# A change to a kernel

A Trainium2 kernel in raw Bass. Each change is traced through the code before it is run; then its result is given, and at the end why.

## The inputs

From the reference program:

~~~python
D_MODEL = 2048
BATCH = 1
SEQ = 256
DEPTH = 1
HEAD_DIM = 64
MIX_WIDTH = D_MODEL
SWA_WIDTH = 3 * MIX_WIDTH // 8
SWA_HEADS = SWA_WIDTH // HEAD_DIM
SWA_KV_HEADS = SWA_HEADS // 3
SWA_GROUP = SWA_HEADS // SWA_KV_HEADS
WINDOW = 128
SWA_BLOCK = 128
REL_BUCKETS = 32
REL_MAX_DIST = 128
GLA_WIDTH = 3 * MIX_WIDTH // 8
GLA_HEADS = 4
GLA_DV = GLA_WIDTH // GLA_HEADS
GLA_DK = GLA_DV // 2
GLA_LOWRANK = 16
GLA_CHUNK = 64
GATE_NORMALIZER = 16.0
GATE_LOG_MIN = -1.0
SB_WIDTH = MIX_WIDTH - SWA_WIDTH - GLA_WIDTH
SB_HEADS = SB_WIDTH // HEAD_DIM
SB_BLOCK = 128
D_FF = 4 * D_MODEL
RMS_EPS = 1e-6
NEG_INF = -1e30
PROJ_SIZES = (
    SWA_WIDTH, SWA_KV_HEADS * HEAD_DIM, SWA_KV_HEADS * HEAD_DIM,
    GLA_HEADS * GLA_DK, GLA_HEADS * GLA_DK, GLA_WIDTH, GLA_WIDTH, GLA_LOWRANK,
    SB_WIDTH, SB_WIDTH, SB_WIDTH,
)
PROJ_WIDTH = sum(PROJ_SIZES)
HEAD_DIM_2 = 128
N_Q_HEADS = 8
N_KV_HEADS = 2
GQA_GROUP = N_Q_HEADS // N_KV_HEADS
ATTN_WIDTH = N_Q_HEADS * HEAD_DIM_2
def setup_inputs(seed=0):
    out = dict(first_inputs(seed))
    for name, value in second_inputs(seed + 1).items():
        if name != "x":
            out[name + "_2"] = value
    return out
def setup_inputs(seed=0):
    import zlib
    import numpy as np
    out = dict(_drawn_inputs(seed))
    spreads = {}
    factors = {'swa_sinks': 4.109,
     'gla_gate_b': 4.218,
     'gla_norm': 3.739,
     'sb_out_norm': 2.838,
     'rel_bias_table_2': 8.0,
     'b_ada_2': 2.762,
     'pre_norm_g_2': 8.0,
     'post_norm_g_2': 8.0,
     'attn_sink_2': 8.0,
     'pool_scale_2': 8.0,
     'b_merge_2': 39.248,
     'swa_out_norm': 2.961}
    for name, (base, spread) in spreads.items():
        noise = np.random.default_rng([zlib.crc32(name.encode()), seed]).standard_normal(out[name].shape)
        drawn = base * np.exp(spread * noise) if base else spread * noise
        out[name] = __import__('jax').numpy.asarray(drawn.astype(out[name].dtype))
    for name, factor in factors.items():
        out[name] = (out[name] * factor).astype(out[name].dtype)
    return out
~~~

## The kernel

This version passes the check below. Parts that the changes do not touch are left out, as marked.

~~~python
import math
from contextlib import ExitStack
import numpy as np
import concourse.bass as bass
from concourse import mybir
from concourse.alu_op_type import AluOpType as ALU
P = 128
D_MODEL = 2048
TOK = 256
NT = TOK // P
KC = D_MODEL // P
NW = 512
D_FF = 4 * D_MODEL
EPS = 1e-6
NEG = -1e30
HD = 64
SWA_HEADS, SWA_KV, SWA_GROUP, SWA_W = 12, 4, 3, 768
GLA_HEADS, GLA_DK, GLA_DV, GLA_RANK, GLA_CHUNK = 4, 96, 192, 16, 64
SB_HEADS, SB_W = 8, 512
Q_HEADS2, KV_HEADS2, HD2 = 8, 2, 128
POOL_SIZES = (2, 4, 8, 16)
PGW = 256
BUCKETS = 32
WINDOW = 128
TAB = 512
BUCKET_ROWS = BUCKETS + 1
RAW, SPLIT, AHEAD = 8, 4, 3
SUB = 2
WARM_UP = (2, 3, 4)
ADA_W = 3 * D_MODEL // 4
V_MIX, V_MLP, V_PRE, V_GAIN, V_C, V_POOL, V_FIN, V_MER, V_COLS = 0, 16, 32, 48, 64, 80, 88, 104, 136
C_ID, C_TRI, C_REV, C_SUFFIX, C_STRICT, C_NEG, C_ONES, C_CHUNK = range(8)
def constants():
    a, b = np.arange(P)[:, None], np.arange(P)[None, :]
    same = (a // GLA_CHUNK) == (b // GLA_CHUNK)
    chunk = np.zeros((P, P))
    chunk[:, 0], chunk[:, 1] = np.arange(P) < GLA_CHUNK, np.arange(P) >= GLA_CHUNK
    mats = [a == b, (a <= b) & same, (a > b) & same, a >= b, a < b,
            np.where(a < b, 0.0, NEG), np.ones((P, P)), chunk]
    mats = np.stack([np.asarray(m, np.float32) for m in mats], 1)
    def buckets(n, exact, span):
        f = np.float32
        ratio = np.log(np.maximum(n, 1).astype(f) / f(exact)).astype(f) / f(math.log(WINDOW / exact))
        large = exact + (ratio * f(span - exact)).astype(np.int32)
        return np.where(n < exact, n, np.minimum(large, span - 1))
    dist = np.arange(TAB) - (TOK - 1)
    one = np.zeros((2, BUCKET_ROWS, TAB), np.float32)
    causal = np.where((dist >= 0) & (dist < WINDOW), buckets(np.maximum(dist, 0), BUCKETS // 2, BUCKETS), BUCKETS)
    half = BUCKETS // 2
    both = np.where(-dist > 0, half, 0) + buckets(np.abs(dist), half // 2, half)
    both = np.where(np.abs(dist) <= WINDOW, both, BUCKETS)
    one[0, causal, np.arange(TAB)] = 1.0
    one[1, both, np.arange(TAB)] = 1.0
    one = np.ascontiguousarray(one.transpose(1, 0, 2))
    pool = np.zeros((TOK, len(POOL_SIZES), TOK), np.float32)
    for g, w in enumerate(POOL_SIZES):
        for t in range(TOK):
            lo, hi = max(t - w // 2, 0), min(t + w // 2, TOK)
            pool[lo:hi, g, t] = np.float32(1.0) / np.float32(hi - lo)
            pool[t, g, t] -= 1.0
    return mats, one, pool
SWA_END = SWA_W + 2 * SWA_KV * HD
BLR_AT = SWA_END + 2 * GLA_HEADS * GLA_DK + 2 * GLA_HEADS * GLA_DV
SB_AT = BLR_AT + GLA_RANK
TAIL_AT = SWA_END + 4 * NW
ALL = tuple(range(KC // SUB))
IN_COLS = [(0, NW), (NW, NW), (2 * NW, SWA_END - 2 * NW),
# ... lines 68 to 72 left out
def straight_subs():
    def block(w, col, n, pairs, lhs, bank, first=True, last=True, turned=0):
        return [(w, P * SUB * p, col, n, lhs, SUB * p, bank, first and k == 0, last and k == len(pairs) - 1, turned)
                for k, p in enumerate(pairs)]
    first = []
    for b, (col, n) in enumerate(IN_COLS):
        first += block("w_in", col, n, ALL, "X", b % 2)
    swa_sb, gla = (0, 1, 2, 6, 7), (3, 4, 5)
    first += block("w_out", 0, NW, swa_sb, "X", 1, last=False)
    first += block("w_out", NW, NW, swa_sb, "X", 0, last=False)
    first += block("w_out", 0, NW, gla, "X", 1, first=False)
    first += block("w_out", NW, NW, gla, "X", 0, first=False)
    first += block("w_out", 2 * NW, NW, ALL, "X", 1)
    first += block("w_out", 3 * NW, NW, ALL, "X", 0)
    third = []
    for b, (col, n) in enumerate(IN2_COLS):
        third += block("w_in_2", col, n, ALL, "Y", (b + 1) % 2, turned=IN2_TURNED[b])
    fifth = []
    for n in range(4):
        fifth += block("w_out_2", n * NW, NW, ALL, "M", n % 2)
    return {"P1": first, "P3": third, "P5": fifth}
STRAIGHT = straight_subs()
QUARTERS = 4
MLP_SUBS, MERGE_SUBS = 8 * len(ALL), 3 * len(ALL)
PHASE = {}
_at = 0
for _name, _n, _turns in (("P1", len(STRAIGHT["P1"]), None), ("P2", MLP_SUBS, QUARTERS),
# ... lines 100 to 103 left out
SUBS = _at
OUT_AT = 8 * len(IN_COLS)
STAGES = []
def stage(phase, slot, name, P=0, A=0, D=0, G=0):
    STAGES.append((phase, slot, name, dict(P=P, A=A, D=D, G=G)))
# ... lines 109 to 119 left out
for _g, _s in enumerate((24, 30, 36)):
# ... lines 121 to 170 left out
for _n, _s in enumerate((100, 103, 111, 119)):
    stage("P1", _s, f"out{_n}", D=2)
    stage("P1", min(_s + 2, 119), f"res_T{_n}", P=2, A=2, D=2)
    stage("P1", min(_s + 2, 119), f"out_sq{_n}", A=2)
    if _n == 1:
        stage("P1", _s + 3, "ada_zero", G=1)
for _j in range(4):
    stage("P2", 8 * _j + 7, f"up{_j}", A=1, D=1)
    stage("P2", 8 * _j + 8, f"hid{_j}", A=1, D=1)
stage("P2", 34, "mlp_rms", D=3)
for _n in range(4):
    stage("P2", 39 + 8 * _n, f"down{_n}", A=4, D=4)
stage("P2", 63, "ada_sum", P=1)
stage("P2", 63, "ada_put", A=1)
stage("P3", -1, "mod", P=1, D=1)
stage("P3", -1, "fin_stat", D=3, G=1)
stage("P3", -1, "h2_T0", P=4, A=4, D=12)
stage("P3", 0, "h2_scale", D=4)
for _k in range(4):
    stage("P3", 2 + _k, f"h2_T{_k + 1}", P=1, A=1, D=2)
stage("P3", 7, "inb0", A=1)
stage("P3", 8, "gate_row", D=1)
stage("P3", 10, "x_fin0", D=1)
stage("P3", 12, "x_fin1", D=1)
stage("P3", 15, "inb1", A=1)
for _g, _s in enumerate((17, 24, 31, 38)):
# ... lines 197 to 219 left out
for _n in range(4):
# ... lines 221 to 225 left out
    for phase, (_, _, turns) in PHASE.items():
# ... lines 227 to 238 left out
BASE, TURN, BY_SLOT = counts()
assert [s[:2] for s in STAGES] == sorted([s[:2] for s in STAGES]), "stages in the order of their slots"
def step(e, name, k, turn=None):
    phase, before_, steps = BASE[name]
    assert 0 <= k <= steps[e], (e, name, k)
    n = before_[e] + k
    return n if turn is None else turn * TURN[phase][e] + n
def done(e, name, turn=None):
    return step(e, name, BASE[name][2][e], turn)
def program(nc, t, out):
    f32, f32r = mybir.dt.float32, mybir.dt.float32r
    ACT = mybir.ActivationFunctionType
    AX = mybir.AxisListType
    ctx = ExitStack()
    with ctx:
        def sem(name):
            return ctx.enter_context(nc.semaphore(name))
        KB = 1024
        base = (nc.sbuf_base + 31) // 32 * 32
        room = nc.sbuf_usable_end - base
        ctx.enter_context(nc.sbuf_tensor("fence", [P, room // 4 - 16], f32))
        def put(name, at, shape, dt=f32):
            size = (4 * int(np.prod(shape[1:])) + 31) // 32 * 32
            assert at + size <= room - 64, (name, at, size, room)
            return nc.alloc_sbuf_tensor_at(name, shape, dt, offset=base + at), at + size
        raw, at = put("raw", 0, [P, RAW, SUB, NW])
        w_hi, at = put("w_hi", at, [P, SPLIT, SUB, NW], f32r)
        w_lo, at = put("w_lo", at, [P, SPLIT, SUB, NW], f32r)
        x, at = put("x_res", at, [P, NT, D_MODEL])
        X_AT = at
        x_hi, at = put("X_hi", at, [P, KC, TOK], f32r)
        x_lo, at = put("X_lo", at, [P, KC, TOK], f32r)
        mats, at = put("mats", at, [P, 8, P])
        vecs, at = put("vecs_sb", at, [P, V_COLS])
        stat, at = put("stat", at, [P, 96])
        small, at = put("small", at, [P, 96])
        half, at = put("minus_half", at, [P, 8])
        cs, at = put("c_silu", at, [P, KC])
        ada_v, at = put("ada_v", at, [P, 2, KC])
        pre_g, at = put("pre_gain", at, [P, KC])
        sinks, at = put("sinks", at, [P, SWA_HEADS + Q_HEADS2])
        nsinks, at = put("nsinks", at, [P, SWA_HEADS + Q_HEADS2])
        AR = at
        Y_AT = (room - 64 - 32 * KB) // 32 * 32
        y_hi, _ = put("Y_hi", Y_AT, [P, KC, TOK], f32r)
        y_lo, _ = put("Y_lo", Y_AT + 16 * KB, [P, KC, TOK], f32r)
        swa, at = put("swa", AR, [P, NT, SWA_END])
        sbp, at = put("sbp", at, [P, NT, 3 * SB_W])
        gla, at = put("gla", at, [P, NT, SB_AT - SWA_END])
        M1_AT = at
        bias1, at = put("bias1", M1_AT, [P, SWA_HEADS, TOK])
        HT_AT = at
        heads_T, at = put("heads_T", HT_AT, [HD, 16, TOK])
        PR_AT = at
        probs, at = put("probs", PR_AT, [P, 1536])
        probs_T, at = put("probs_T", at, [P, 1536])
        soft, at = put("soft", at, [P, 1536])
        assert at <= room - 64, (at, room)
        onehot, _ = put("onehot_sb", PR_AT, [BUCKET_ROWS, 2, TAB])
        rel, _ = put("rel_sb", PR_AT + 4 * KB, [BUCKET_ROWS, SWA_HEADS + Q_HEADS2])
        tab, _ = put("tab_sb", PR_AT + 8 * KB, [SWA_HEADS, 2, TAB])
        GW = GLA_HEADS * GLA_DK
        GV = GLA_HEADS * GLA_DV
        lg, at = put("log_gate", M1_AT, [P, NT, GW])
        e_dec, at = put("e_dec", at, [P, NT, GW])
        e_inv, at = put("e_inv", at, [P, NT, GW])
        e_end, at = put("e_end", at, [P, NT, GW])
        assert at <= HT_AT
        qd_T, at = put("qd_T", HT_AT, [GLA_DK, NT, GLA_HEADS, P])
        ki_T, at = put("ki_T", at, [GLA_DK, NT, GLA_HEADS, P])
        sc_T, at = put("sc_T", at, [P, NT, GLA_HEADS, P])
        blr_T, at = put("blr_T", at, [GLA_RANK + 1, TOK])
        gw, at = put("gw_sb", at, [GLA_RANK + 1, GW])
        dec, at = put("decay", at, [GLA_DK, GLA_HEADS, 2 * NT])
        assert at <= PR_AT
        state, at = put("state", PR_AT, [GLA_DK, 3, GLA_HEADS, GLA_DV])
        k_inv, at = put("k_inv", PR_AT + 9 * KB, [P, NT, GW])
        ada_w, at = put("ada_w", AR, [P, 2, ADA_W])
        hid, at = put("hid", at, [P, NT, NW])
        x_nf, at = put("x_nf", at, [P, NT, NW])
        norm_f, at = put("norm_f", at, [P, D_MODEL])
        mod, _ = put("mod_rows", at, [2 * KC, P])
        acc, at = put("ada_acc", at + 6 * KB, [P, QUARTERS * ADA_W])
        row, at = put("gate_row", at - 4 * D_MODEL, [P, D_MODEL])
        assert at <= Y_AT, (at, Y_AT)
        y_n, _ = put("y_n", X_AT, [P, NT, D_MODEL])
        tmp_T, _ = put("tmp_T", X_AT + 16 * KB, [P, 4, NW])
# ... lines 326 to 332 left out
        ya, at = put("ya", AR, [P, Q_HEADS2, TOK])
        v2, at = put("v2", at, [P, NT, KV_HEADS2 * P])
        probs2_T, at = put("probs2_T", AR + 12 * KB, [P, 4, 2, P])
        ga, at = put("ga", at, [P, 8, TOK])
        yp, _ = put("yp", at, [P, 8, TOK])
        u, at = put("u", at, [P, NT, 1024])
        post, _ = put("post_gain", at, [P, D_MODEL])
        gp, at = put("gp", at, [P, 8, TOK])
        pool_m, at = put("pool_m", at, [P, NT, 4, TOK])
        sig, _ = put("sig", AR, [P, 2, 4, TOK])
        m_hi, at = put("M_hi", AR + 16 * KB, [P, KC, TOK], f32r)
        m_lo, at = put("M_lo", at, [P, KC, TOK], f32r)
        o_sb, _ = put("o_sb", AR, [P, NT, D_MODEL])
        sq, _ = put("sq", X_AT, [P, NT, NW])
        G = ctx.enter_context(nc.psum_tensor("G", [P, 2, NT, NW], f32))
        S = ctx.enter_context(nc.psum_tensor("S", [P, 4, NW], f32))
        mod_row = nc.dram_tensor("mod_scratch", (2 * D_MODEL,), f32, kind="Internal").ap()
        scratch = nc.dram_tensor("bias_scratch", (SWA_HEADS + Q_HEADS2, TAB), f32, kind="Internal").ap()
        ident = mats[:, C_ID, :]
        OPER = {"X": (x_hi, x_lo), "Y": (y_hi, y_lo), "M": (m_hi, m_lo)}
# ... lines 353 to 356 left out
        pe_side, act_side, dve_side, pool_side = (sem(n) for n in ("pe_side", "act_side", "dve_side", "pool_side"))
        SIDE = dict(P=pe_side, A=act_side, D=dve_side, G=pool_side)
        x_in = [sem(f"x_in{k}") for k in range(4)]
        ident_in, vecs_in, mod_out, mod_in = (sem(n) for n in ("ident_in", "vecs_in", "mod_out", "mod_in"))
        const_in, gate_w_in, table_in, tab_out, bias1_in, bias2_in = (sem(n) for n in (
            "const_in", "gate_w_in", "table_in", "tab_out", "bias1_in", "bias2_in"))
        bada_in, norm_f_in, post_in, pool_in, grp_in = (sem(n) for n in (
            "bada_in", "norm_f_in", "post_in", "pool_in", "grp_in"))
        ada_in = [sem(f"ada_in{k}") for k in range(2)]
        ada_free = sem("ada_free")
        c_ready, setup = sem("c_ready"), sem("setup")
        out_done = sem("out_done")
        zeros_ready = sem("zeros_ready")
        def enter(eng, name, turn=None):
            phase, before_, _ = BASE[name]
            for e in "PADG":
                if before_[e]:
                    n = before_[e]
                    eng.wait_ge(SIDE[e], n if turn is None else turn * TURN[phase][e] + n)
# ... lines 376 to 394 left out
        def count(s, loop, k=0):
            return s + k if loop is None else loop[0] * loop[1] + s + k
        def x_chunks(name):
            k = int(name[-1])
            return list(range(4 * k, 4 * k + 4))
        def mix_chunks(name):
            return {"0": [0, 1, 2, 3, 4, 5, 12, 13], "1": [14, 15], "2": list(range(6, 12))}[name[-1]]
        def last_chunks(name):
            k = int(name[-1])
            return list(range(8)) if k == 0 else [2 * k + 6, 2 * k + 7]
        def chunked(tile):
            return tile[:, :, :].rearrange("p a (c q) -> p (a c) q", q=TOK)
        block = ctx.enter_context(nc.Block())
        def width(s):
            a0, n0, _ = PHASE["P1"]
            return STRAIGHT["P1"][s][3] if s < a0 + n0 else NW
        @block.sync
        def _(sp):
            def load(s, loop, w, row0, col, n):
                if s >= RAW:
                    sp.wait_ge(lo_ready, count(s, loop, 1 - RAW))
                k = s % RAW
                sp.dma_start(raw[:, k, :, 0:n], w[row0:row0 + P * SUB, col].rearrange("(c p) n -> p c n", p=P)
                             ).then_inc(raw_in[k], 16)
            def load_dyn(s, loop, w, row0, col):
                sp.wait_ge(lo_ready, count(s, loop, 1 - RAW))
                k = s % RAW
                sp.dma_start(raw[:, k, :, :], w[row0, col].rearrange("(c p) n -> p c n", p=P)
                             ).then_inc(raw_in[k], 16)
            def load_x(k):
                sp.dma_start(x[:, :, NW * k:NW * (k + 1)], t["x"][:, NW * k:NW * (k + 1)]
                             .rearrange("(t p) n -> p t n", p=P)).then_inc(x_in[k], 16)
            def straight(phase):
                at0 = PHASE[phase][0]
                for s, (w, row0, col, n, *_r) in enumerate(STRAIGHT[phase]):
                    if phase == "P1" and s in (1, 3, 5):
                        load_x((s + 1) // 2)
                    load(at0 + s, None, t[w], row0, slice(col, col + n), n)
            sp.dma_start(mats[:, C_ID, :], t["mats"][:, C_ID, :]).then_inc(ident_in, 16)
            load_x(0)
            sp.dma_start(vecs[:, :], t["vecs"]).then_inc(vecs_in, 16)
            straight("P1")
            at0, n, turns = PHASE["P2"]
            with sp.Fori(0, turns) as i:
                for s in range(n):
# ... lines 440 to 443 left out
                    else:
                        load_dyn(at0 + s, (i, n), t["w_mlp_out"], bass.ds(i * D_MODEL + P * SUB * p, P * SUB),
                                 slice(NW * (b - 4), NW * (b - 3)))
                    if s % 4 == 3:
                        v = s // 4
                        sp.wait_ge(ada_free, i * 32 + 2 * v + 2)
                        sp.dma_start(ada_w[:, v % 2, :], t["w_ada_2"][P * v:P * (v + 1), bass.ds(i * ADA_W, ADA_W)]).then_inc(ada_in[v % 2], 16)
            straight("P3")
            at0, n, turns = PHASE["P4"]
# ... lines 453 to 460 left out
            for k in range(8):
                sp.wait_ge(dve_side, step("D", "fin", k + 1))
                tt, c = k % 2, slice(NW * (k // 2), NW * (k // 2 + 1))
                sp.dma_start(out[P * tt:P * (tt + 1), c], o_sb[:, tt, c]).then_inc(out_done, 16)
            sp.wait_ge(out_done, 128)
        @block.tensor
        def _(pe):
            def swap(out_, in_):
                return nc.tensor.transpose(out_, in_, ident)
# ... lines 470 to 499 left out
            def warm_up(n):
                for _ in range(n):
                    nc.tensor.matmul(S[:, 3, :], soft[:, 0:P], soft[:, 0:NW], start=True, stop=True)
            waits = {}
            def need(phase, s, e, value):
                waits.setdefault((phase, s), []).append((SIDE[e], value))
# ... lines 506 to 577 left out
            def turn_chunks(name, src, chunks, i=None, gain=None):
                enter(pe, name.replace("res_T", "out"), i)
                for k in range(len(chunks) // 2):
                    if name.startswith("res_T"):
                        pe.wait_ge(dve_side, step("D", name.replace("res_T", "out"), k + 1))
                    if k >= 4:
                        pe.wait_ge(act_side, step("A", name, k - 3, i))
                        pe.wait_ge(dve_side, step("D", name, k - 3, i))
                    if name == "h2_T0":
                        pe.wait_ge(dve_side, step("D", name, k + 1))
                    for c in range(2):
                        f = src(chunks[2 * k + c])
                        for tt in range(NT):
                            ins = swap(S[:, k % 4, TOK * c + P * tt:TOK * c + P * (tt + 1)], f(tt))
                    ins.then_inc(pe_side, 1)
            def cols(tile, at=0):
                return lambda c: (lambda tt: tile[:, tt, P * (c - at):P * (c - at + 1)])
            def stages(name, i):
                if not BASE[name][2]["P"]:
                    return
                if name.startswith("x_T"):
                    pe.wait_ge(ident_in, 16)
                    pe.wait_ge(x_in[int(name[-1])], 16)
                    turn_chunks(name, cols(x), x_chunks(name))
# ... lines 602 to 611 left out
                if name.startswith("h2_T"):
                    return turn_chunks(name, cols(y_n), last_chunks(name))
                if name == "mod":
                    pe.wait_ge(mod_in, 16)
                    pe.wait_ge(dve_side, step("D", "down2", 2, QUARTERS - 1))
                    nc.tensor.transpose(G[:, 1, 0, 0:2 * KC], mod[:, :], mats[0:2 * KC, C_ID, 0:2 * KC]).then_inc(pe_side, 1)
                    for _ in range(WARM_UP[2]):
                        nc.tensor.matmul(G[:, 1, 1, :], mats[:, C_ONES, :], norm_f[:, 0:NW], start=True, stop=True)
                    return
                enter(pe, "up0" if name == "ada_sum" else name, i)
                if name == "bias_tab":
                    pe.wait_ge(table_in, 48)
                    nc.tensor.matmul(S[0:SWA_HEADS, 0, :], rel[:, 0:SWA_HEADS], onehot[:, 0, :], start=True, stop=True)
                    nc.tensor.matmul(S[0:Q_HEADS2, 1, :], rel[:, SWA_HEADS:], onehot[:, 1, :],
                                     start=True, stop=True).then_inc(pe_side, 1)
                elif name[:5] in ("swa_T", "sb_T0", "sb_T1"):
                    src, h0 = (swa, 8 * int(name[-1])) if name[0:3] == "swa" else (sbp, 8 * int(name[-1]))
# ... lines 629 to 748 left out
                                ins = nc.tensor.matmul(S[r, b_, c_], qd_T[:, tt, h, r], state[:, n - 1, h, :],
                                                       start=False, stop=True, skip_group_check=True)
                    ins.then_inc(pe_side, 1)
                elif name == "ada_sum":
                    pe.wait_ge(ada_free, i * 32 + 4 + 32)
                    for k in range(3):
                        a = i * ADA_W + NW * k
                        ins = nc.tensor.matmul(S[:, k, :], mats[:, C_ONES, :], acc[:, bass.ds(a, NW)],
                                               start=True, stop=True)
                    ins.then_inc(pe_side, 1)
                elif name[:5] == "win_L":
                    g = int(name[-1])
                    tt, h0 = g % 2, 4 * (g // 2)
# ... lines 762 to 800 left out
        def _(act):
            def main(s, loop, slot, *_r):
                k = s % RAW
                n = width(s)
                v = 16 * (s // RAW + 1)
                act.wait_ge(raw_in[k], v if loop is None else loop[0] * (16 * loop[1] // RAW) + v)
                if s >= SPLIT:
                    act.wait_ge(used, count(s, loop, 1 - SPLIT))
                nc.scalar.activation(w_hi[:, s % SPLIT, :, 0:n], raw[:, k, :, 0:n], ACT.Copy).then_inc(hi_ready, 1)
            def halves(name, dst, chunks, i=None, gain=None):
                enter(act, name, i)
                if name == "x_T0":
                    act.wait_ge(vecs_in, 16)
                for k in range(len(chunks) // 2):
                    act.wait_ge(pe_side, step("P", name, k + 1, i))
                    c = chunks[2 * k]
                    if name in ("mix_T0", "mix_T1"):
                        act.wait_ge(used, OUT_AT - len(ALL) + c // SUB + 1)
                    src = S[:, k % 4, :].rearrange("p (c q) -> p c q", c=2)
                    if gain is None:
                        nc.scalar.activation(dst[:, c:c + 2, :], src, ACT.Copy).then_inc(act_side, 1)
                    else:
                        for d in range(2):
                            ins = nc.scalar.activation(dst[:, c + d, :], src[:, d, :], ACT.Copy,
                                                       scale=vecs[:, gain + c + d:gain + c + d + 1])
                        ins.then_inc(act_side, 1)
            def mean_square(name, tile, n, col):
                flat = S[:, :, :].rearrange("p a b -> p (a b)")
                for tt in range(NT):
                    if tt:
                        act.wait_ge(act_side, step("A", name, tt))
                    nc.scalar.activation(flat[:, 0:n], tile(tt), ACT.Square, scale=n ** -0.5,
                                         accum_out=stat[:, col + tt:col + tt + 1]).then_inc(act_side, 1)
            def stages(name, i):
# ... lines 835 to 964 left out
                elif name[:2] == "up":
                    b = int(name[2:])
                    act.wait_ge(used, count(PHASE["P2"][0], (i, MLP_SUBS), 8 * (b + 1)))
                    nc.scalar.activation(hid[:, :, :], G[:, (b + 1) % 2, :, :], ACT.Relu).then_inc(act_side, 1)
                elif name[:3] == "hid":
                    b = int(name[3:])
                    nc.scalar.activation(x_hi[:, 4 * b:4 * b + 4, :], chunked(hid), ACT.Copy).then_inc(act_side, 1)
                elif name == "ada_put":
                    act.wait_ge(pe_side, done("P", "ada_sum", i))
                    nc.scalar.activation(acc[:, bass.ds(i * ADA_W, ADA_W)], S[:, 0:3, :].rearrange("p a b -> p (a b)"),
                                         ACT.Copy).then_inc(act_side, 1)
                elif name[:4] == "down":
                    n = int(name[4:])
                    for k in range(4):
# ... lines 979 to 1035 left out
        def _(dve):
            def main(s, loop, slot, phase=None, i=None, local=None):
                k, n = s % RAW, width(s)
                dve.wait_ge(hi_ready, count(s, loop, 1))
                nc.vector.tensor_tensor(w_lo[:, s % SPLIT, :, 0:n], raw[:, k, :, 0:n], w_hi[:, s % SPLIT, :, 0:n],
                                        ALU.subtract).then_inc(lo_ready, 1)
                if phase == "P2" and local % 2 == 0:
                    v, hf = local // 4, (local // 2) % 2
                    if local == 0:
                        dve.wait_ge(bada_in, 16)
                    if hf == 0:
                        dve.wait_ge(ada_in[v % 2], i * 128 + 16 * (v // 2 + 1))
                    dve.wait_ge(ada_free, i * 32 + 2 * v + hf + 3)
                    wide_ = ADA_W // 2
                    a = acc[:, bass.ds(i * ADA_W + wide_ * hf, wide_)]
                    nc.vector.scalar_tensor_tensor(a, ada_w[:, v % 2, wide_ * hf:wide_ * (hf + 1)], cs[:, v:v + 1], a,
                                                   ALU.mult, ALU.add).then_inc(ada_free, 1)
            def halves(name, hi, lo, chunks, i=None, gain=None):
                enter(dve, name, i)
                if name == "x_T0":
                    dve.wait_ge(vecs_in, 16)
                for k in range(len(chunks) // 2):
                    dve.wait_ge(act_side, step("A", name, k + 1, i))
                    c = chunks[2 * k]
                    src = S[:, k % 4, :].rearrange("p (c q) -> p c q", c=2)
                    if gain is None:
                        nc.vector.tensor_tensor(lo[:, c:c + 2, :], src, hi[:, c:c + 2, :],
                                                ALU.subtract).then_inc(dve_side, 1)
                    else:
                        for d in range(2):
                            ins = nc.vector.scalar_tensor_tensor(
                                lo[:, c + d, :], src[:, d, :], vecs[:, gain + c + d:gain + c + d + 1],
                                hi[:, c + d, :], ALU.mult, ALU.subtract)
                        ins.then_inc(dve_side, 1)
            def rms_sum():
                nc.vector.tensor_reduce(stat[:, 56:58], stat[:, 48:56].rearrange("p (t n) -> p t n", t=2), axis=AX.X,
                                        op=ALU.add).then_inc(dve_side, 1)
                dve.wait_ge(dve_side, step("D", "o3", 1))
                nc.vector.tensor_scalar(stat[:, 58:60], stat[:, 56:58], EPS, None, ALU.add).then_inc(dve_side, 1)
            def wide(ap, n):
                return ap.unsqueeze(2).broadcast_to([ap.shape[0], ap.shape[1], n])
# ... lines 1077 to 1087 left out
            def softmax_sum(name, nh):
                first_step = 1 if name[:5] == "win_M" else 2
                nc.vector.tensor_tensor(small[:, 60:60 + nh], small[:, 36:36 + nh], small[:, 48:48 + nh],
                                        ALU.add).then_inc(dve_side, 1)
                dve.wait_ge(dve_side, step("D", name, first_step))
                nc.vector.reciprocal(small[:, 72:72 + nh], small[:, 60:60 + nh]).then_inc(dve_side, 1)
            def stages(name, i):
# ... lines 1095 to 1247 left out
                elif name == "mlp_rms":
                    nc.vector.tensor_reduce(stat[:, 40:42], stat[:, 32:40].rearrange("p (t n) -> p t n", t=2), axis=AX.X,
                                            op=ALU.add).then_inc(dve_side, 1)
                    dve.wait_ge(dve_side, step("D", name, 1, i))
                    nc.vector.tensor_scalar(stat[:, 42:44], stat[:, 40:42], EPS, None, ALU.add).then_inc(dve_side, 1)
                    dve.wait_ge(dve_side, step("D", name, 2, i))
                    nc.vector.reciprocal(stat[:, 44:46], stat[:, 42:44]).then_inc(dve_side, 1)
                elif name[:4] == "down":
                    n = int(name[4:])
                    dve.wait_ge(used, count(PHASE["P2"][0], (i, MLP_SUBS), 8 * (n + 5)))
                    c = slice(NW * n, NW * (n + 1))
                    for tt in range(NT):
                        nc.vector.scalar_tensor_tensor(x[:, tt, c], G[:, (n + 1) % 2, tt, :], stat[:, 44 + tt:45 + tt],
                                                       x[:, tt, c], ALU.mult, ALU.add).then_inc(dve_side, 1)
                    if n == 0:
                        dve.wait_ge(norm_f_in, 16)
                    for tt in range(NT):
                        dve.wait_ge(dve_side, step("D", name, 1 + tt, i))
                        nc.vector.tensor_tensor(x_nf[:, tt, :], x[:, tt, c], norm_f[:, c], ALU.mult).then_inc(dve_side, 1)
                elif name == "fin_stat":
                    nc.vector.tensor_reduce(stat[:, 80:84], stat[:, 64:80].rearrange("p (t n) -> p t n", t=4), axis=AX.X,
                                            op=ALU.add).then_inc(dve_side, 1)
                    dve.wait_ge(dve_side, step("D", name, 1))
                    nc.vector.tensor_scalar(stat[:, 84:86], stat[:, 80:82], EPS, None, ALU.add).then_inc(dve_side, 1)
                    dve.wait_ge(dve_side, step("D", name, 2))
                    nc.vector.scalar_tensor_tensor(stat[:, 86:88], stat[:, 84:86], EPS, stat[:, 82:84],
                                                   ALU.mult, ALU.add).then_inc(dve_side, 1)
                elif name[:5] == "x_fin":
                    tt = int(name[-1])
                    nc.vector.scalar_tensor_tensor(x[:, tt, :], x[:, tt, :], stat[:, 84 + tt:85 + tt], norm_f[:, :],
                                                   ALU.mult, ALU.mult).then_inc(dve_side, 1)
                elif name == "vectors":
                    dve.wait_ge(const_in, 48)
                    nc.vector.tensor_scalar(nsinks[:, :], sinks[:, :], -1.0, None, ALU.mult)
                    nc.vector.tensor_tensor(pre_g[:, :], vecs[:, V_PRE:V_PRE + KC], vecs[:, V_FIN:V_FIN + KC],
                                            ALU.mult).then_inc(dve_side, 1)
                elif name == "gate_row":
                    dve.wait_ge(post_in, 16)
                    nc.vector.tensor_tensor(row[:, :], acc[:, 2 * D_MODEL:], post[:, :], ALU.mult).then_inc(dve_side, 1)
                elif name[:5] == "win_L":
                    g = int(name[-1])
                    dve.wait_ge(pe_side, done("P", name))
# ... lines 1290 to 1332 left out
                elif name == "br_p":
# ... lines 1334 to 1336 left out
                    dve.wait_ge(dve_side, step("D", name, 1, i))
                    nc.vector.tensor_tensor(sig[:, 0, :, :], sig[:, 0, :, :], sig[:, 1, :, :], ALU.add).then_inc(dve_side, 1)
                    dve.wait_ge(act_side, done("A", name, i))
                    nc.vector.tensor_tensor(m_lo[:, bass.ds(i * 4, 4), :], sig[:, 0, :, :], m_hi[:, bass.ds(i * 4, 4), :],
                                            ALU.subtract).then_inc(dve_side, 1)
                elif name[0] == "o":
                    n = int(name[1:])
                    dve.wait_ge(used, PHASE["P5"][0] + 8 * (n + 1))
                    c = slice(NW * n, NW * (n + 1))
                    for tt in range(NT):
                        dve.wait_ge(act_side, step("A", name, tt + 1))
                        if n == 3 and tt == 1:
# ... lines 1349 to 1351 left out
                elif name == "fin":
                    dve.wait_ge(pool_side, done("G", name))
                    for n in range(4):
                        c = slice(NW * n, NW * (n + 1))
                        for tt in range(NT):
                            nc.vector.scalar_tensor_tensor(o_sb[:, tt, c], o_sb[:, tt, c], stat[:, 58 + tt:59 + tt],
                                                           x[:, tt, c], ALU.mult, ALU.add).then_inc(dve_side, 1)
                else:
                    raise AssertionError(name)
# ... lines 1361 to 1363 left out
        def _(pool):
            def one_over_rms(name, src, dst, n, k0=0):
                nc.gpsimd.tensor_scalar(stat[:, dst:dst + n], stat[:, src:src + n], EPS, None, ALU.add).then_inc(pool_side, 1)
                pool.wait_ge(pool_side, step("G", name, k0 + 1))
                nc.gpsimd.tensor_tensor(stat[:, dst:dst + n], stat[:, dst:dst + n], half[:, 0:n], ALU.pow).then_inc(pool_side, 1)
            def load(dst, src, arrived):
                pool.dma_start(dst, src).then_inc(arrived, 16)
            def skewed(at_, heads):
                ap = scratch[:, :]
                return bass.AP(tensor=ap.tensor, offset=at_, ap=[[1, P], [TAB, heads], [1, TOK]])
# ... lines 1374 to 1388 left out
            enter(pool, "x_stat")
            pool.wait_ge(act_side, done("A", "x_stat"))
            one_over_rms("x_stat", 0, 2, 2)
            enter(pool, "gla_ones")
            nc.gpsimd.memset(blr_T[:, :], 1.0).then_inc(pool_side, 1)
            load(gw[0:GLA_RANK, :], t["gla_gate_w"], gate_w_in)
            load(gw[GLA_RANK:GLA_RANK + 1, :], t["gla_gate_b"], gate_w_in)
            enter(pool, "sb_N")
            pool.wait_ge(act_side, done("A", "sb_N"))
            one_over_rms("sb_N", 8, 10, 2)
            enter(pool, "swa_N")
            pool.wait_ge(act_side, done("A", "swa_N"))
            one_over_rms("swa_N", 4, 6, 2)
            enter(pool, "gla_O")
            pool.wait_ge(act_side, done("A", "gla_O"))
            one_over_rms("gla_O", 16, 24, 8)
            enter(pool, "ada_zero")
            nc.gpsimd.memset(acc[:, 0:D_MODEL], 0.0).then_inc(ada_free, 4)
            nc.gpsimd.memset(acc[:, D_MODEL:], 0.0).then_inc(pool_side, 1)
            pool.wait_ge(pool_side, done("G", "ada_zero"))
            pool.wait_ge(ada_free, 4)
            load(acc[0:1, :], t["b_ada_2"], bada_in)
            load(norm_f[:, :], t["norm_final"].partition_broadcast(P), norm_f_in)
            pool.wait_ge(act_side, done("A", "ada_put", QUARTERS - 2))
            load(mod_row[:], acc[0:1, 0:2 * D_MODEL], mod_out)
            pool.wait_ge(mod_out, 16)
            load(mod[:, :], mod_row.rearrange("(c p) -> c p", p=P), mod_in)
            pool.wait_ge(dve_side, done("D", "fin_stat"))
            nc.gpsimd.tensor_tensor(stat[:, 84:88], stat[:, 84:88], half[:, 0:4], ALU.pow).then_inc(pool_side, 1)
            load(post[:, :], t["post_norm_g_2"].partition_broadcast(P), post_in)
            enter(pool, "inb0")
            for tt in range(NT):
                load(bias2[:, tt, :, :], skewed(SWA_HEADS * TAB + P * tt, Q_HEADS2), bias2_in)
            load(pool_m[:, :, :, :], t["pool_m"].rearrange("(t p) g n -> p t g n", p=P), pool_in)
            enter(pool, "pool_1")
            load(w_grp[:, :, :, :], t["w_pool_group_2"].rearrange("g (c p) n -> p g c n", p=P), grp_in)
            pool.wait_ge(dve_side, step("D", "o3", 2))
            nc.gpsimd.tensor_tensor(stat[:, 58:60], stat[:, 58:60], half[:, 0:2], ALU.pow).then_inc(pool_side, 1)
WEIGHTS = ("w_in", "w_out", "w_mlp_in", "w_mlp_out", "w_ada_2", "w_in_2", "w_merge_2", "w_branch_attn_2",
           "w_branch_pool_2", "w_out_2", "w_pool_group_2", "gla_gate_w")
def kernel(**inputs):
# ... lines 1430 to 1432 left out
    def by_feature(v):
        return v.reshape(-1, P).T
    gains = np.concatenate([a["swa_out_norm"][0]] + [a["gla_norm"][0]] * GLA_HEADS + [a["sb_out_norm"][0]])
    mats, onehot, pool_m = constants()
# ... lines 1437 to 1446 left out
    t = {k: nc.dram_tensor(f"in_{k}", v.shape, mybir.dt.from_np(v.dtype), kind="ExternalInput").ap()
         for k, v in arrays.items()}
    out = nc.dram_tensor("out", (TOK, D_MODEL), mybir.dt.float32, kind="ExternalOutput").ap()
# ... lines 1450 to 1453 left out
~~~

## The check

Each version is built for the chip and then run in the instruction-level simulator with its race detector on. The run must end, and the outputs must be finite and agree with the reference within bounds. A version can fail by a data race, a semaphore race, a deadlock, NaN or inf, wrong values, a read of memory that it has not written, or a refusal by the build. The simulator fills memory that was never written with NaN and refuses most reads of bytes that still belong to an earlier tile. The race detector takes semaphore waits and drains, with what follows from them, as order. Queue order serves between TensorE's matmuls and transposes, except in the row-tile case below; on another engine it does not order a compute instruction's write after an earlier compute instruction's read, whatever the distance. It also counts as data races, when nothing orders them, two engines on one PSUM bank and 32-partition quadrant, reads included; two matmuls from different row tiles of one tiling mode into one bank and quadrant; and two Pool instructions in which different Q7 cores both read or both write the same 16 partitions, the cores being counted from each operand's start partition. A wait on an engine's compute instruction covers its earlier compute instructions. Most reads of SBUF or PSUM bytes last written under another tensor's name are refused, padding included.

## Change 1, to the kernel above

~~~diff
--- before.py
+++ after.py
@@ -28,6 +28,9 @@
 SUB = 2
 WARM_UP = (2, 3, 4)
 ADA_W = 3 * D_MODEL // 4
+GRP = 32
+FOLD = slice(32, 32 + GRP)
+ADA_ROWS = 3 * D_MODEL // P
 V_MIX, V_MLP, V_PRE, V_GAIN, V_C, V_POOL, V_FIN, V_MER, V_COLS = 0, 16, 32, 48, 64, 80, 88, 104, 136
 C_ID, C_TRI, C_REV, C_SUFFIX, C_STRICT, C_NEG, C_ONES, C_CHUNK = range(8)
 def constants():
@@ -35,6 +38,7 @@
     same = (a // GLA_CHUNK) == (b // GLA_CHUNK)
     chunk = np.zeros((P, P))
     chunk[:, 0], chunk[:, 1] = np.arange(P) < GLA_CHUNK, np.arange(P) >= GLA_CHUNK
+    chunk[:, FOLD] = np.arange(P)[:, None] % GRP == np.arange(GRP)[None, :]
     mats = [a == b, (a <= b) & same, (a > b) & same, a >= b, a < b,
             np.where(a < b, 0.0, NEG), np.ones((P, P)), chunk]
     mats = np.stack([np.asarray(m, np.float32) for m in mats], 1)
@@ -93,6 +97,9 @@
     return {"P1": first, "P3": third, "P5": fifth}
 STRAIGHT = straight_subs()
 QUARTERS = 4
+ADA_OPS = [0, 2, 4, 6, 7, 9, 11, 13, 14, 16, 18, 20, 21, 23, 25, 27, 28, 30, 32, 34, 35, 37, 39, 41, 42, 44, 46, 48,
+           49, 51, 53, 55]
+ADA_LOADS = [5 + 7 * _v // 2 for _v in range(16)]
 MLP_SUBS, MERGE_SUBS = 8 * len(ALL), 3 * len(ALL)
 PHASE = {}
 _at = 0
@@ -172,16 +179,14 @@
     stage("P1", _s, f"out{_n}", D=2)
     stage("P1", min(_s + 2, 119), f"res_T{_n}", P=2, A=2, D=2)
     stage("P1", min(_s + 2, 119), f"out_sq{_n}", A=2)
-    if _n == 1:
-        stage("P1", _s + 3, "ada_zero", G=1)
 for _j in range(4):
     stage("P2", 8 * _j + 7, f"up{_j}", A=1, D=1)
     stage("P2", 8 * _j + 8, f"hid{_j}", A=1, D=1)
 stage("P2", 34, "mlp_rms", D=3)
 for _n in range(4):
+    if _n == 3:
+        stage("P2", 58, "ada_fold", D=2)
     stage("P2", 39 + 8 * _n, f"down{_n}", A=4, D=4)
-stage("P2", 63, "ada_sum", P=1)
-stage("P2", 63, "ada_put", A=1)
 stage("P3", -1, "mod", P=1, D=1)
 stage("P3", -1, "fin_stat", D=3, G=1)
 stage("P3", -1, "h2_T0", P=4, A=4, D=12)
@@ -189,7 +194,8 @@
 for _k in range(4):
     stage("P3", 2 + _k, f"h2_T{_k + 1}", P=1, A=1, D=2)
 stage("P3", 7, "inb0", A=1)
-stage("P3", 8, "gate_row", D=1)
+stage("P3", 8, "gate_sum", P=1, D=1)
+stage("P3", 9, "gate_row", P=1, D=1)
 stage("P3", 10, "x_fin0", D=1)
 stage("P3", 12, "x_fin1", D=1)
 stage("P3", 15, "inb1", A=1)
@@ -317,9 +323,15 @@
         hid, at = put("hid", at, [P, NT, NW])
         x_nf, at = put("x_nf", at, [P, NT, NW])
         norm_f, at = put("norm_f", at, [P, D_MODEL])
-        mod, _ = put("mod_rows", at, [2 * KC, P])
-        acc, at = put("ada_acc", at + 6 * KB, [P, QUARTERS * ADA_W])
-        row, at = put("gate_row", at - 4 * D_MODEL, [P, D_MODEL])
+        acc, at = put("ada_acc", at, [P, ADA_W])
+        acc_T, at = put("ada_acc_T", at, [P, ADA_W])
+        at = max(at, AR + 42 * KB)
+        ada_sum, at = put("ada_sum", at, [P, QUARTERS * ADA_W // GRP])
+        b_ada, at = put("b_ada", at, [ADA_ROWS, P])
+        post, at = put("post_gain", at, [KC, P])
+        gate_T, at = put("gate_T", at, [KC, P])
+        gate_v, at = put("gate_v", at, [P, KC])
+        row, at = put("gate_row", AR + 50 * KB, [P, D_MODEL])
         assert at <= Y_AT, (at, Y_AT)
         y_n, _ = put("y_n", X_AT, [P, NT, D_MODEL])
         tmp_T, _ = put("tmp_T", X_AT + 16 * KB, [P, 4, NW])
@@ -336,7 +348,6 @@
         ga, at = put("ga", at, [P, 8, TOK])
         yp, _ = put("yp", at, [P, 8, TOK])
         u, at = put("u", at, [P, NT, 1024])
-        post, _ = put("post_gain", at, [P, D_MODEL])
         gp, at = put("gp", at, [P, 8, TOK])
         pool_m, at = put("pool_m", at, [P, NT, 4, TOK])
         sig, _ = put("sig", AR, [P, 2, 4, TOK])
@@ -346,7 +357,7 @@
         sq, _ = put("sq", X_AT, [P, NT, NW])
         G = ctx.enter_context(nc.psum_tensor("G", [P, 2, NT, NW], f32))
         S = ctx.enter_context(nc.psum_tensor("S", [P, 4, NW], f32))
-        mod_row = nc.dram_tensor("mod_scratch", (2 * D_MODEL,), f32, kind="Internal").ap()
+        gate_row = nc.dram_tensor("gate_scratch", (KC, P), f32, kind="Internal").ap()
         scratch = nc.dram_tensor("bias_scratch", (SWA_HEADS + Q_HEADS2, TAB), f32, kind="Internal").ap()
         ident = mats[:, C_ID, :]
         OPER = {"X": (x_hi, x_lo), "Y": (y_hi, y_lo), "M": (m_hi, m_lo)}
@@ -357,11 +368,11 @@
         pe_side, act_side, dve_side, pool_side = (sem(n) for n in ("pe_side", "act_side", "dve_side", "pool_side"))
         SIDE = dict(P=pe_side, A=act_side, D=dve_side, G=pool_side)
         x_in = [sem(f"x_in{k}") for k in range(4)]
-        ident_in, vecs_in, mod_out, mod_in = (sem(n) for n in ("ident_in", "vecs_in", "mod_out", "mod_in"))
+        ident_in, vecs_in, gate_out, gate_in = (sem(n) for n in ("ident_in", "vecs_in", "gate_out", "gate_in"))
         const_in, gate_w_in, table_in, tab_out, bias1_in, bias2_in = (sem(n) for n in (
             "const_in", "gate_w_in", "table_in", "tab_out", "bias1_in", "bias2_in"))
-        bada_in, norm_f_in, post_in, pool_in, grp_in = (sem(n) for n in (
-            "bada_in", "norm_f_in", "post_in", "pool_in", "grp_in"))
+        b_ada_in, norm_f_in, post_in, pool_in, grp_in = (sem(n) for n in (
+            "b_ada_in", "norm_f_in", "post_in", "pool_in", "grp_in"))
         ada_in = [sem(f"ada_in{k}") for k in range(2)]
         ada_free = sem("ada_free")
         c_ready, setup = sem("c_ready"), sem("setup")
@@ -444,9 +455,9 @@
                     else:
                         load_dyn(at0 + s, (i, n), t["w_mlp_out"], bass.ds(i * D_MODEL + P * SUB * p, P * SUB),
                                  slice(NW * (b - 4), NW * (b - 3)))
-                    if s % 4 == 3:
-                        v = s // 4
-                        sp.wait_ge(ada_free, i * 32 + 2 * v + 2)
+                    if s in ADA_LOADS:
+                        v = ADA_LOADS.index(s)
+                        sp.wait_ge(ada_free, i * 32 + 2 * v + 1)
                         sp.dma_start(ada_w[:, v % 2, :], t["w_ada_2"][P * v:P * (v + 1), bass.ds(i * ADA_W, ADA_W)]).then_inc(ada_in[v % 2], 16)
             straight("P3")
             at0, n, turns = PHASE["P4"]
@@ -590,6 +601,14 @@
                         for tt in range(NT):
                             ins = swap(S[:, k % 4, TOK * c + P * tt:TOK * c + P * (tt + 1)], f(tt))
                     ins.then_inc(pe_side, 1)
+            def fold(out_, c0, n):
+                nc.tensor.matmul(out_, b_ada[:, :], mats[0:ADA_ROWS, C_ID, c0:c0 + n], start=True, stop=False,
+                                 skip_group_check=True)
+                sums = ada_sum[:, 4 * c0:4 * (c0 + n)].rearrange("p (c q) -> p q c", q=P // GRP)
+                for q in range(P // GRP):
+                    ins = nc.tensor.matmul(out_[GRP * q:GRP * (q + 1), :], mats[:, C_CHUNK, FOLD], sums[:, q, :],
+                                           start=False, stop=True, skip_group_check=True)
+                ins.then_inc(pe_side, 1)
             def cols(tile, at=0):
                 return lambda c: (lambda tt: tile[:, tt, P * (c - at):P * (c - at + 1)])
             def stages(name, i):
@@ -612,13 +631,14 @@
                 if name.startswith("h2_T"):
                     return turn_chunks(name, cols(y_n), last_chunks(name))
                 if name == "mod":
-                    pe.wait_ge(mod_in, 16)
+                    pe.wait_ge(b_ada_in, 16)
+                    pe.wait_ge(const_in, 48)
                     pe.wait_ge(dve_side, step("D", "down2", 2, QUARTERS - 1))
-                    nc.tensor.transpose(G[:, 1, 0, 0:2 * KC], mod[:, :], mats[0:2 * KC, C_ID, 0:2 * KC]).then_inc(pe_side, 1)
+                    fold(G[:, 1, 0, 0:2 * KC], 0, 2 * KC)
                     for _ in range(WARM_UP[2]):
                         nc.tensor.matmul(G[:, 1, 1, :], mats[:, C_ONES, :], norm_f[:, 0:NW], start=True, stop=True)
                     return
-                enter(pe, "up0" if name == "ada_sum" else name, i)
+                enter(pe, name, i)
                 if name == "bias_tab":
                     pe.wait_ge(table_in, 48)
                     nc.tensor.matmul(S[0:SWA_HEADS, 0, :], rel[:, 0:SWA_HEADS], onehot[:, 0, :], start=True, stop=True)
@@ -749,13 +769,10 @@
                                 ins = nc.tensor.matmul(S[r, b_, c_], qd_T[:, tt, h, r], state[:, n - 1, h, :],
                                                        start=False, stop=True, skip_group_check=True)
                     ins.then_inc(pe_side, 1)
-                elif name == "ada_sum":
-                    pe.wait_ge(ada_free, i * 32 + 4 + 32)
-                    for k in range(3):
-                        a = i * ADA_W + NW * k
-                        ins = nc.tensor.matmul(S[:, k, :], mats[:, C_ONES, :], acc[:, bass.ds(a, NW)],
-                                               start=True, stop=True)
-                    ins.then_inc(pe_side, 1)
+                elif name == "gate_sum":
+                    fold(S[:, 0, 0:KC], 2 * KC, KC)
+                elif name == "gate_row":
+                    swap(S[0:KC, 1, 0:P], gate_v[:, :]).then_inc(pe_side, 1)
                 elif name[:5] == "win_L":
                     g = int(name[-1])
                     tt, h0 = g % 2, 4 * (g // 2)
@@ -969,10 +986,6 @@
                 elif name[:3] == "hid":
                     b = int(name[3:])
                     nc.scalar.activation(x_hi[:, 4 * b:4 * b + 4, :], chunked(hid), ACT.Copy).then_inc(act_side, 1)
-                elif name == "ada_put":
-                    act.wait_ge(pe_side, done("P", "ada_sum", i))
-                    nc.scalar.activation(acc[:, bass.ds(i * ADA_W, ADA_W)], S[:, 0:3, :].rearrange("p a b -> p (a b)"),
-                                         ACT.Copy).then_inc(act_side, 1)
                 elif name[:4] == "down":
                     n = int(name[4:])
                     for k in range(4):
@@ -1039,17 +1052,17 @@
                 dve.wait_ge(hi_ready, count(s, loop, 1))
                 nc.vector.tensor_tensor(w_lo[:, s % SPLIT, :, 0:n], raw[:, k, :, 0:n], w_hi[:, s % SPLIT, :, 0:n],
                                         ALU.subtract).then_inc(lo_ready, 1)
-                if phase == "P2" and local % 2 == 0:
-                    v, hf = local // 4, (local // 2) % 2
-                    if local == 0:
-                        dve.wait_ge(bada_in, 16)
+                if phase == "P2" and local in ADA_OPS:
+                    v, hf = ADA_OPS.index(local) // 2, ADA_OPS.index(local) % 2
                     if hf == 0:
                         dve.wait_ge(ada_in[v % 2], i * 128 + 16 * (v // 2 + 1))
-                    dve.wait_ge(ada_free, i * 32 + 2 * v + hf + 3)
                     wide_ = ADA_W // 2
-                    a = acc[:, bass.ds(i * ADA_W + wide_ * hf, wide_)]
-                    nc.vector.scalar_tensor_tensor(a, ada_w[:, v % 2, wide_ * hf:wide_ * (hf + 1)], cs[:, v:v + 1], a,
-                                                   ALU.mult, ALU.add).then_inc(ada_free, 1)
+                    a, w = acc[:, wide_ * hf:wide_ * (hf + 1)], ada_w[:, v % 2, wide_ * hf:wide_ * (hf + 1)]
+                    if v == 0:
+                        nc.vector.tensor_scalar(a, w, cs[:, 0:1], None, ALU.mult).then_inc(ada_free, 1)
+                    else:
+                        dve.wait_ge(ada_free, i * 32 + 2 * v + hf + 2)
+                        nc.vector.scalar_tensor_tensor(a, w, cs[:, v:v + 1], a, ALU.mult, ALU.add).then_inc(ada_free, 1)
             def halves(name, hi, lo, chunks, i=None, gain=None):
                 enter(dve, name, i)
                 if name == "x_T0":
@@ -1252,6 +1265,13 @@
                     nc.vector.tensor_scalar(stat[:, 42:44], stat[:, 40:42], EPS, None, ALU.add).then_inc(dve_side, 1)
                     dve.wait_ge(dve_side, step("D", name, 2, i))
                     nc.vector.reciprocal(stat[:, 44:46], stat[:, 42:44]).then_inc(dve_side, 1)
+                elif name == "ada_fold":
+                    dve.wait_ge(ada_free, i * 32 + 3 + 32)
+                    nc.vector.transpose(acc_T[:, :], acc[:, :]).then_inc(dve_side, 1)
+                    dve.wait_ge(dve_side, step("D", name, 1, i))
+                    n = ADA_W // GRP
+                    nc.vector.tensor_reduce(ada_sum[:, bass.ds(i * n, n)], acc_T[:, :].rearrange("p (b k) -> p b k", k=GRP),
+                                            axis=AX.X, op=ALU.add).then_inc(dve_side, 1)
                 elif name[:4] == "down":
                     n = int(name[4:])
                     dve.wait_ge(used, count(PHASE["P2"][0], (i, MLP_SUBS), 8 * (n + 5)))
@@ -1281,9 +1301,13 @@
                     nc.vector.tensor_scalar(nsinks[:, :], sinks[:, :], -1.0, None, ALU.mult)
                     nc.vector.tensor_tensor(pre_g[:, :], vecs[:, V_PRE:V_PRE + KC], vecs[:, V_FIN:V_FIN + KC],
                                             ALU.mult).then_inc(dve_side, 1)
+                elif name == "gate_sum":
+                    dve.wait_ge(pe_side, done("P", name))
+                    nc.vector.tensor_copy(gate_v[:, :], S[:, 0, 0:KC]).then_inc(dve_side, 1)
                 elif name == "gate_row":
+                    dve.wait_ge(pe_side, done("P", name))
                     dve.wait_ge(post_in, 16)
-                    nc.vector.tensor_tensor(row[:, :], acc[:, 2 * D_MODEL:], post[:, :], ALU.mult).then_inc(dve_side, 1)
+                    nc.vector.tensor_tensor(gate_T[:, :], S[0:KC, 1, 0:P], post[:, :], ALU.mult).then_inc(dve_side, 1)
                 elif name[:5] == "win_L":
                     g = int(name[-1])
                     dve.wait_ge(pe_side, done("P", name))
@@ -1342,6 +1366,8 @@
                 elif name[0] == "o":
                     n = int(name[1:])
                     dve.wait_ge(used, PHASE["P5"][0] + 8 * (n + 1))
+                    if n == 0:
+                        dve.wait_ge(gate_in, 16)
                     c = slice(NW * n, NW * (n + 1))
                     for tt in range(NT):
                         dve.wait_ge(act_side, step("A", name, tt + 1))
@@ -1402,24 +1428,21 @@
             enter(pool, "gla_O")
             pool.wait_ge(act_side, done("A", "gla_O"))
             one_over_rms("gla_O", 16, 24, 8)
-            enter(pool, "ada_zero")
-            nc.gpsimd.memset(acc[:, 0:D_MODEL], 0.0).then_inc(ada_free, 4)
-            nc.gpsimd.memset(acc[:, D_MODEL:], 0.0).then_inc(pool_side, 1)
-            pool.wait_ge(pool_side, done("G", "ada_zero"))
-            pool.wait_ge(ada_free, 4)
-            load(acc[0:1, :], t["b_ada_2"], bada_in)
+            enter(pool, "out1")
+            pool.sem_inc(ada_free, 3)
+            load(b_ada[:, :], t["b_ada_2"].rearrange("a (c p) -> (a c) p", p=P), b_ada_in)
+            load(post[:, :], t["post_norm_g_2"].rearrange("(c p) -> c p", p=P), post_in)
             load(norm_f[:, :], t["norm_final"].partition_broadcast(P), norm_f_in)
-            pool.wait_ge(act_side, done("A", "ada_put", QUARTERS - 2))
-            load(mod_row[:], acc[0:1, 0:2 * D_MODEL], mod_out)
-            pool.wait_ge(mod_out, 16)
-            load(mod[:, :], mod_row.rearrange("(c p) -> c p", p=P), mod_in)
             pool.wait_ge(dve_side, done("D", "fin_stat"))
             nc.gpsimd.tensor_tensor(stat[:, 84:88], stat[:, 84:88], half[:, 0:4], ALU.pow).then_inc(pool_side, 1)
-            load(post[:, :], t["post_norm_g_2"].partition_broadcast(P), post_in)
             enter(pool, "inb0")
             for tt in range(NT):
                 load(bias2[:, tt, :, :], skewed(SWA_HEADS * TAB + P * tt, Q_HEADS2), bias2_in)
             load(pool_m[:, :, :, :], t["pool_m"].rearrange("(t p) g n -> p t g n", p=P), pool_in)
+            pool.wait_ge(dve_side, done("D", "gate_row"))
+            load(gate_row[:, :], gate_T[:, :], gate_out)
+            pool.wait_ge(gate_out, 16)
+            load(row[:, :], gate_row.rearrange("c p -> (c p)").partition_broadcast(P), gate_in)
             enter(pool, "pool_1")
             load(w_grp[:, :, :, :], t["w_pool_group_2"].rearrange("g (c p) n -> p g c n", p=P), grp_in)
             pool.wait_ge(dve_side, step("D", "o3", 2))
~~~

### Trace

1. Hunks in order.
- Constants `GRP = 32`, `FOLD = slice(32, 64)`, `ADA_ROWS = 48`; `chunk[:, FOLD]` becomes the selector p % 32 == j.
- `ADA_OPS` (32 slots), `ADA_LOADS` (5, 8, 12, 15, ... 57).
- Stages: `ada_zero`, `ada_sum`, `ada_put` go; `ada_fold` (D=2, slot 58), `gate_sum`, `gate_row` (P=1, D=1) come.
- SBUF: `acc`, `acc_T` [128, 1536], `ada_sum` [128, 192], `b_ada`, `post`, `gate_T`, `gate_v`, `row` at AR+50 KB.
- DRAM `gate_scratch`; semaphores `gate_out`, `gate_in`, `b_ada_in`.
- SP: `ada_w` loads at `ADA_LOADS`, new `ada_free` value.
- PE: `fold` into `G[:, 1, 0]` (bank 2) and `S[:, 0]`; `gate_row` transpose into `S[0:16, 1]`.
- ACT: `ada_put` removed.
- DVE: accumulation into `acc` per turn, `ada_fold`, `gate_sum`, `gate_row`, `gate_in` wait at `o0`.
- Pool: memsets removed, `sem_inc(ada_free, 3)`, new loads, gate round trip.

2. Do the `ada_w` loads and their readers block each other? `ada_free` starts at 3 and op j = 2v+hf of turn i brings it to 32i+j+4. Load v waits for `i * 32 + 2 * v + 1`, which is op 2v−3, the second-half reader of v−2 in the same slot. For i=0: v=0 needs 1, v=1 needs 3, both from Pool; v=2 needs 5 (op 1, local 2); v=15 needs 31 (op 27, local 48). For i=1, v=0 needs 33 (op 29 of turn 0, v=14, slot 0). The slot reuse is covered. `raw` loads at s need `lo_ready` of sub s−8. Load v=0 follows raw load 5 and needs `lo_ready` only up to local −3; load v=15 follows raw load 57, needs `lo_ready` of 49, and its op sits at local 53. SP runs ahead of DVE throughout, so no cycle forms on the printed lines.

3. Read-after-write within the accumulation. For v ≥ 1 the wait is `i * 32 + 2 * v + hf + 2`, that is op j−2, the previous write of the same half. At i=0, v=1, hf=0 the value is 4 (op 0); at v=15, hf=1 it is 33 (op 29). `ada_fold` waits for `i * 32 + 35`, op 31. These match.

4. Is the overwrite of `acc` at the start of a turn ordered after the previous turn's transpose? `ada_fold` of turn i issues `nc.vector.transpose(acc_T[:, :], acc[:, :]).then_inc(dve_side, 1)`, a read of all of `acc`. At local 0 of turn i+1, `nc.vector.tensor_scalar(a, w, cs[:, 0:1], None, ALU.mult)` writes `acc[:, 0:768]`; the `v == 0` branch carries no `ada_free` wait. The check does not accept queue order for a write after a read on DVE. However, the next line of `ada_fold` is `dve.wait_ge(dve_side, step("D", name, 1, i))`, a wait by the same engine on the transpose's own increment. Every later DVE instruction, op 0 and op 1 of the next turn included, follows it. The same wait comes after op 31's wait, so the write-after-write is covered as well. Closed by that line.

5. Is the next turn's transpose into `acc_T` ordered after the `tensor_reduce` that reads it? The reduce is step 2 of `ada_fold`. `down3` follows at slot 63 and holds `dve.wait_ge(dve_side, step("D", name, 1 + tt, i))`, a count above the reduce's. A wait on an engine's later compute instruction covers its earlier compute instructions, so turn i+1's transpose is ordered.

6. Is `ada_sum` complete for `mod`? `fold(G[:, 1, 0, 0:32], 0, 32)` reads `ada_sum[:, 0:128]`; turns write 48 columns each, so turns 0 to 2 (0:144) suffice. PE waits on `step("D", "down2", 2, 3)`, past turn 2's `ada_fold`. Turn 3's reduce writes 144:192, disjoint from 0:128. `gate_sum` reads 128:192 after `enter(pe, "gate_sum")`, which covers all D steps before it.

7. Arithmetic. The Trainium skill page "VectorE: DVE Perf Modes" states that the DVE transpose works on separate 32×32 blocks. So `acc_T[32g+j, 32b+k] = acc[32g+k, 32b+j]`, and the reduce gives `ada_sum[32g+j, b]`, the sum over quadrant g for column 32b+j. With b = 4c+q, the selector matmul sums over g: `out_[32q+j, c]` is the total for feature 128c+32q+j. The first matmul adds `b_ada[c0+c, p]`, feature 128(c0+c)+p. This equals the layout the old transpose of `mod` left. `gate_T[c, p]`, the transposed `gate_v` times `post[c, p]`, flattened `(c p)` and broadcast, reproduces the old `row`.

8. PSUM flags in `fold`. The `start=True` matmul writes all 128 partitions, columns 0:n, setting the bits; the four `start=False` matmuls add on partitions 32q to 32q+32, legal column tiles at 0/32/64/96. The first matmul has K=48, the rest K=128, all starting at row 0, so no two different row tiles meet. Warm-up goes to bank 3. The `mats[:, C_CHUNK, FOLD]` read follows `const_in ≥ 48`.

9. Banks `S[:, 0]` and `S[:, 1]` in P3. `enter` at `gate_sum` waits for ACT and DVE of `h2_T4` and `inb0`. DVE copies after `done("P", "gate_sum")`. The `gate_row` transpose enters after the DVE copy and uses bank 1. Later PE stages enter after DVE's `gate_row`. The multiply has one PSUM input and `post`, both 16 partitions from 0: legal.

10. Addresses from AR. `ada_w` 0–12, `hid` 12–16, `x_nf` 16–20, `norm_f` 20–28, `acc` 28–34, `acc_T` 34–40 KB. Then from 42 KB: `ada_sum` 768 B, `b_ada`, `post`, `gate_T` 512 B each, `gate_v` 64 B, ending 2368 B past 42 KB. `row` is 50–58 KB; the old one was 28+6+24−8 = 50 KB, identical. P3 tiles: `probs2_T` 12–16, `ga` 16–24, `u` 24–32, `gp` 32–40, `pool_m` 40–48 KB.

11. Does `pool_m` (40–48 KB) overlap the new tiles at 42–44.3 KB? It does, fully. Pool runs `enter(pool, "inb0")`, the `bias2` loads, then `load(pool_m[:, :, :, :], ...)`, and only after that `pool.wait_ge(dve_side, done("D", "gate_row"))`. `enter` waits for the counts before `inb0` (slot 7), that is up to `h2_T4`. `gate_sum` (slot 8) reads `b_ada` and `ada_sum[:, 128:192]` on PE, DVE writes `gate_v`, reads `post` and writes `gate_T` at slot 9. None waits on `pool_in`, and the load waits on none of them. In the passing code, `gate_row` read `acc[:, 4096:]` at 50–58 KB and `post` at 32–40 KB, both outside 40–48 KB; the conflict is new.

12. Which form comes first? The `pool_m` DMA also writes over `ada_sum[:, 0:128]` and `b_ada`, read by `mod` on PE; `enter` covers that. It writes over `post`, whose DMA is ordered only by `post_in`, first awaited at DVE `gate_row`; Pool has not waited on it, so two DMA writes to the same bytes are unordered at the moment the `pool_m` load runs. That write-after-write conflict exists before `gate_sum`. The load issues once `h2_T4` ends, while `gate_sum` additionally needs eight subs and `inb0`. The subsequent PE read of `b_ada` is unordered too and would also find bytes under the name `pool_m`.

13. Remaining places. `row` load follows `gate_out`; `o0` waits on `gate_in`. The body of `counts`, `gemm`, `walk` and the tiles of lines 326–332 are left out and are not assessed.

14. Weighing. Steps 2 to 9 close. Step 11 is a fault on every schedule: the `pool_m` DMA at 40–48 KB has no order against `post`'s load, the `gate_sum` reads and the `gate_v`/`gate_T` writes. The unordered write over `post` is expected to be met first, as a data race; a refused read of `b_ada` under another tensor's name is the second candidate, and wrong gate values would follow either way.

Verdict before the run: it fails with a data race (chance of passing: 3 in 100).

### Result

The version failed with a data race.

~~~text
RaceCondition: Single-core race (core 0)
READ(b_ada_97) without proper synchronization with prior op WRITE(pool_m_117) that updates pool_in to 16, but this READ only waited on pool_in >= 0. The prior op is SDMA packets on SWDGE queue 0 (qPoolDynamic) engines 0,1,2,3,4,5,6,7,8,9,10,11,12,13,14,15 (#16 on engine 0).
Prior Instruction I-12034 :  PL DMACopy out=[dt.float32@pool_m_117_set:[[2048, 128], [1024, 2], [1, 1024]]] in=[dt.float32@in_pool_m_set:[[1024, 128], [131072, 2], [1, 1024]]] queue=qPoolDynamic mode=Copy oob_is_err=True cce_op=AluOpType.bypass single_packet=False ant_dge_precooked=False  update:S[pool_in]+=16
Current Instruction I-5279 :  PE Matmult wait:S[pool_side]>=10 out=[dt.float32@S_set:[[2048, 128], [1, 16]]] in=[dt.float32@mats_55_set+32:[[1024, 48], [1, 16]], dt.float32@b_ada_97_set:[[128, 48], [1, 128]]] start_tensor_calc=True stop_tensor_calc=False tile_size=(64, 128) tile_position=(0, 0) 
~~~

## Trying a fix

Step 11 found it: `READ(b_ada_97)` is the first matmul of `fold` in `gate_sum`, and `WRITE(pool_m_117)`, counted by `pool_in`, is the load over 42 to 44.3 KB. Step 12 ranked the `post` write first instead. Issuing `pool_m` after `gate_out` guards every overlapped tile.

~~~diff
--- before.py
+++ after.py
@@ -1439,8 +1439,8 @@
             for tt in range(NT):
                 load(bias2[:, tt, :, :], skewed(SWA_HEADS * TAB + P * tt, Q_HEADS2), bias2_in)
-            load(pool_m[:, :, :, :], t["pool_m"].rearrange("(t p) g n -> p t g n", p=P), pool_in)
             pool.wait_ge(dve_side, done("D", "gate_row"))
             load(gate_row[:, :], gate_T[:, :], gate_out)
             pool.wait_ge(gate_out, 16)
+            load(pool_m[:, :, :, :], t["pool_m"].rearrange("(t p) g n -> p t g n", p=P), pool_in)
             load(row[:, :], gate_row.rearrange("c p -> (c p)").partition_broadcast(P), gate_in)
             enter(pool, "pool_1")
~~~

DVE's `gate_row` follows both PE reads, the `gate_v` copy and `post_in`; `gate_out` covers the DMA read of `gate_T`. So `pool_m` comes after every use of the tiles under it. No count or address changes, and `gate_row` needs nothing from `pool_m`, so no cycle appears. What remains is a fault that the stop hid: the `row` broadcast at 50 to 58 KB, its reader in the left-out `o` lines, or the gate values. That risk looks small. Chance of passing: 88 in 100.

The patched version passed the check.

The run confirms that the new place of the `pool_m` load ends the reported race and that the gate values hold; it was not run on a chip. The patch cures the fault: the tiles still lie under `pool_m`, but it now lands after their last reads. The load now waits for the gate stages and for the copy of `gate_T` to DRAM; it can still run beside the load of `row`. Another place to mend is the base `AR + 42 * KB`; the left-out lines 326 to 332 may place tiles where a new base would go.

## Why change 1 failed

Bytes that two tiles share in turn need an order from the last use of the first tile to the first write of the second. `enter(pool, "inb0")` gave that order only up to the stage before slot 7. Before the change, separate addresses protected the slot-8 reads. A chip could be harmed: by the Trainium skill page "DMA: Bandwidth & Descriptors", a DMA's waits happen only on the issuing sequencer before dispatch, and Pool waited for none of those reads.

The trace in hindsight. Step 11 decided it. Steps 12 and 14 ranked the pair wrongly: "The unordered write over `post` is expected to be met first". Step 12's claim that the two writes are unordered, which step 14 repeats, is not borne out: the run reached the later PE read without a race between them. The step overlooked the `norm_f` load, issued after `post` on the same queue. By the same DMA page, all 16 engines post its increments, each after that engine's earlier writes. DVE waits for `norm_f_in` in `down0`, and Pool waits for DVE's `fin_stat` before it loads `pool_m`. In the patched version the overlap with `post` remains, and DVE's `gate_row`, which waits for `post_in`, orders it directly. Step 12 also overstates the distance with "eight subs": `h2_T4` has slot 5 and `gate_sum` slot 8. Step 11's reading of `enter` rests on the left-out `counts`; step 13 names some other left-out parts.

To carry over. When a change places new SBUF tiles by hand at fixed offsets, add up the tile ranges of every phase in which they are still used. For each overlapping pair, check that the first write of the later tile, by a DMA or an engine, is ordered after the last use of the earlier one, read or write.
